# Gated delta-rule and S5 mixer block with gated feed-forward network

A Trainium2 kernel in Tile, and a series of changes to it. Each change is traced through the code, then its result is given.

The first phase projects four blocks of normalised tokens, each with 512 prompt columns, through `w_in`, runs the convolution, and the gated delta rule and S5 recurrences as generators, and stores their results in DRAM scratch. The second phase loads those results, mixes them, adds the residual and runs the feed-forward part, two blocks at a time. TensorE multiplies by the projection weights in split form, with high and low float32r parts held in `wh`, `wl` and the page tiles, and accumulates in PSUM; ScalarE and VectorE evacuate, while GpSimd takes some of the elementwise work. Generators in `qa`, `qb` and `tail` let the code interleave one block's elementwise work with another's matmuls. Tile derives every semaphore from tile accesses and hands out the slots of each tag, such as the 10 `tm` slots of `tm2`.

## The inputs

The reference program's inputs, by name, type and shape:

~~~text
x_prompt: float32 [1, 2048, 1024]
x_sample: float32 [8, 4, 1024]
state_s5_re: float32 [1, 8, 32, 64]
state_s5_im: float32 [1, 8, 32, 64]
state_gdn: float32 [1, 8, 4, 128, 128]
state_conv: float32 [1, 8, 3, 1536]
meta_tokens: float32 [16, 1024]
norm_mix_pre: float32 [1, 1024]
norm_mix_post: float32 [1, 1024]
norm_ffn_pre: float32 [1, 1024]
norm_ffn_post: float32 [1, 1024]
w_in: float32 [1, 1024, 4616]
s5_A_re: float32 [1, 32, 64]
s5_A_im: float32 [1, 32, 64]
s5_B_re: float32 [1, 32, 64, 16]
s5_B_im: float32 [1, 32, 64, 16]
s5_C_re: float32 [1, 32, 16, 64]
s5_C_im: float32 [1, 32, 16, 64]
s5_log_dt: float32 [1, 32]
s5_D: float32 [1, 512]
w_s5_glu_a: float32 [1, 512, 1024]
w_s5_glu_b: float32 [1, 512, 1024]
gdn_conv_w: float32 [1, 4, 1536]
gdn_A_log: float32 [1, 4]
gdn_dt_bias: float32 [1, 4]
gdn_norm: float32 [1, 128]
w_gdn_out: float32 [1, 512, 1024]
w_out: float32 [1, 1024, 1024]
w_ffn_gate: float32 [1, 1024, 2816]
w_ffn_up: float32 [1, 1024, 2816]
w_ffn_down: float32 [1, 2816, 1024]
~~~

## The kernel

This version passes the check below. Parts that the changes do not touch are left out, as marked.

~~~python
import math
from contextlib import ExitStack
import concourse.bass as bass
import concourse.tile as tile
from concourse import mybir
F32 = mybir.dt.float32
F32R = mybir.dt.float32r
I32 = mybir.dt.int32
BF16 = mybir.dt.bfloat16
AF = mybir.ActivationFunctionType
OP = mybir.AluOpType
PSUM = bass.MemoryType.PSUM
P = 128
D = 1024
NM = 16
SEQ = 2048
NB = 4
BLK = SEQ // NB
NSQ = 8
TS = 4
SMP = NSQ * TS
H = 4
FF = 2816
IN_W = 4616
EPS = 1e-6
C_U, C_Q, C_K, C_V, C_Z, C_AB, C_G = 0, 512, 1024, 1536, 2048, 2560, 2568
NL = (NM + SEQ) // 8
UW = NL + 16
YW = NL + 8
SPC = 64
QW = SPC + SEQ
XW = SEQ + SMP
MAGIC = 12582912.0
# ... lines 34 to 36 left out
PW = 560
CW = 592
def ap_of(t, off, dims):
    return bass.AP(tensor=t.tensor, offset=t.offset + off, ap=[list(d) for d in dims])
class Trunk:
    def __init__(self, ctx, tc, io, upto=99):
        self.ctx, self.tc, self.nc, self.io = ctx, tc, tc.nc, io
        self.upto = upto
    def scratch(self, name, shape):
        if name in self.io:
            return self.io[name]
        t = self.tc.dram_tile(list(shape), F32, name=name)
        return t if isinstance(t, bass.AP) else t[tuple(slice(None) for _ in shape)]
    def pool(self, name, bufs, stack=None, **kw):
        return (stack or self.ctx).enter_context(self.tc.tile_pool(name=name, bufs=bufs, **kw))
    def c2(self, name):
        return self.cv.tile([P, CW], F32, tag="c2", bufs=self.nc2, name=name)
    def g2(self, name):
        return self.gd.tile([P, H, P], F32, tag="g2", bufs=8, name=name)
    def rsqrt(self, out, x, mul, add, tag):
        nc, v = self.nc, self.nc.vector
        shp = list(x.shape)
        xx = self.small.tile(shp, F32, tag=f"rsx{tag}", name="rsx")
        t = self.small.tile(shp, F32, tag=f"rst{tag}", name="rst")
        ii = self.small.tile(shp, I32, tag=f"rsi{tag}", name="rsi")
        y = self.small.tile(shp, F32, tag=f"rsy{tag}", name="rsy")
# ... lines 63 to 70 left out
    def exp(self, out, x, tag):
        v = self.nc.vector
        shp = list(x.shape)
        n = self.small.tile(shp, F32, tag=f"exn{tag}", name="exn")
        r = self.small.tile(shp, F32, tag=f"exr{tag}", name="exr")
        e = self.small.tile(shp, I32, tag=f"exe{tag}", name="exe")
# ... lines 77 to 87 left out
    def wload(self, parts, eng=0):
        nc = self.nc
        raw = self.wp.tile([P, 1024], F32, tag="wr", bufs=self.wraw, name="wr")
        hi = self.wp.tile([P, 1024], F32R, tag="wh", bufs=self.wbufs, name="wh")
        lo = self.wp.tile([P, 1024], F32R, tag="wl", bufs=self.wbufs, name="wl")
        n = 0
        for src, c0, c1, a in parts:
            dst = raw[:, c0:c1]
            if a:
                dst = dst.rearrange("p (a m) -> p a m", a=a)
            nc.sync.dma_start(dst, src)
            n = max(n, c1)
        nc.scalar.activation(hi[:, :n], raw[:, :n], AF.Copy)
        c = n * 11 // 32
        nc.gpsimd.tensor_sub(lo[:, :c], raw[:, :c], hi[:, :c].bitcast(F32))
        nc.vector.tensor_sub(lo[:, c:n], raw[:, c:n], hi[:, c:n].bitcast(F32))
        return hi, lo
    def wcols(self, w, c0, m, k=D):
        n = w.shape[1]
        kt = k // P
        return ap_of(w, c0, [[n, P], [P * n, kt], [1, m]])
    def mm3(self, ps, wh, wl, xh, xl, first, last):
        t = self.nc.tensor
        t.matmul(ps, wh, xh, start=first, stop=False)
        t.matmul(ps, wh, xl, start=False, stop=False)
        t.matmul(ps, wl, xh, start=False, stop=last)
    def constants(self):
        nc = self.nc
        c = self.const = self.pool("const", 1)
        self.small = self.pool("small", 2)
        self.g_mix = c.tile([P, 8], F32, name="g_mix")
        nc.sync.dma_start(self.g_mix, ap_of(self.io["norm_mix_pre"], 0, [[1, P], [P, 8]]))
        jp = c.tile([P, P], I32, name="jp")
        nc.gpsimd.iota(jp, pattern=[[1, P]], base=0, channel_multiplier=-1)
        self.ident = c.tile([P, P], F32, name="ident")
        nc.vector.tensor_scalar(self.ident, jp, 0.0, None, op0=OP.is_equal)
        self.triu = c.tile([P, P], F32, name="triu")
        nc.vector.tensor_scalar(self.triu, jp, 0.0, None, op0=OP.is_ge)
        self.mlo = c.tile([P, P], F32, name="mlo")
        nc.vector.tensor_scalar(self.mlo, jp, 0.0, None, op0=OP.is_lt)
        self.perm = c.tile([P, P], F32, name="perm")
        perm = self.small.tile([P, P], F32, tag="permn", bufs=1, name="permn")
        nc.vector.tensor_scalar(self.perm, jp, 64.0, None, op0=OP.is_equal)
        nc.vector.tensor_scalar(perm, jp, -64.0, None, op0=OP.is_equal)
        nc.vector.tensor_sub(self.perm, self.perm, perm)
        self.ones = c.tile([P, P], F32, name="ones")
        nc.vector.memset(self.ones, 1.0)
    def gains(self):
        nc, c = self.nc, self.const
        def col(name, n):
            t = c.tile([P, n], F32, name="c_" + name)
            a = self.io[name]
            nc.sync.dma_start(t, ap_of(a, 0, [[1, P], [P, n]]))
            return t
        self.g_ffn = col("norm_ffn_pre", 8)
        self.g_gdn = col("gdn_norm", 1)
        self.cw = c.tile([P, 4, 12], F32, name="cw")
        nc.sync.dma_start(self.cw, ap_of(self.io["gdn_conv_w"], 0, [[1, P], [1536, 4], [P, 12]]))
        self.alog = c.tile([P, H], F32, name="alog")
        nc.sync.dma_start(self.alog, ap_of(self.io["gdn_A_log"], 0, [[0, P], [1, H]]))
        self.dtb = c.tile([P, H], F32, name="dtb")
        nc.sync.dma_start(self.dtb, ap_of(self.io["gdn_dt_bias"], 0, [[0, P], [1, H]]))
        self.nea = c.tile([P, H], F32, name="nea")
        self.exp(self.nea, self.alog, "h")
        nc.vector.tensor_scalar(self.nea, self.nea, -1.0, None, op0=OP.mult)
    def load_tokens(self, b, meta):
        nc, io = self.nc, self.io
        xp, xs, mt = io["x_prompt"], io["x_sample"], io["meta_tokens"]
        for i in range(5 if b == 0 else 4):
            t = self.tm.tile([P, D], F32, tag="tm", name="xt")
# ... lines 158 to 172 left out
    def rstd_of(self, tiles, tag):
        nc = self.nc
        n = len(tiles)
        ss = self.small.tile([P, 5], F32, tag="ss" + tag, name="ss")
        rs = self.small.tile([P, 5], F32, tag="rs" + tag, name="rs")
# ... lines 178 to 184 left out
    def to_features(self, tiles, gain, hi, lo, inplace):
# ... lines 186 to 188 left out
        for i, (t, r, c) in enumerate(tiles):
            y = t if inplace else self.tm.tile([P, D], F32, tag="tm", name="xn")
# ... lines 191 to 194 left out
        for k0 in range(0, 8, 2):
            ps = self.pt.tile([P, 2, 256], F32, tag="pt", name="pst")
# ... lines 197 to 206 left out
    def pairs(self, it):
        out = []
        for t in it:
            out.append(t)
            if len(out) == 2 or t[2] + t[1] >= BLK + SMP or (t[1] < P):
                yield out
                out = []
        if out:
            yield out
    def proj(self, ps, wh, wl, xh, xl, m, c0, c1, kts=8, koff=0, first=True, last=True):
        for i in range(kts):
            k = i
            a, b = wh[:, koff + i * m:koff + (i + 1) * m], wl[:, koff + i * m:koff + (i + 1) * m]
            self.mm3(ps, a, b, xh[k // 2][:, k % 2, c0:c1], xl[k // 2][:, k % 2, c0:c1],
                     first and i == 0, last and i == kts - 1)
    def p1_setup(self):
        nc, io = self.nc, self.io
        z = self.const.tile([P, 64], F32, name="zero")
        nc.vector.memset(z, 0.0)
        self.zero = z
        for m in range(4):
            for s, c in ((4, NL), (0, NL + 8)):
                nc.sync.dma_start(self.u_d[P * m:P * m + P, s:s + 4, c:c + 8],
                                  z[:, 0:32].rearrange("p (s n) -> p s n", s=4))
        for m in range(12):
            nc.sync.dma_start(ap_of(self.qkv_d, m * P * QW + NM, [[QW, P], [1, 16]]), z[:, 0:16])
        sts = []
        for i in range(2):
            st = self.tm.tile([P, D], F32, tag="tm", name="stc")[:24, :768]
            nc.sync.dma_start(st, io["state_conv"].rearrange("o b j w -> (o b j) w")[:, 768 * i:768 * i + 768])
            sts.append(st)
        self.stT = self.p1c.tile([P, 12, NSQ, 3], F32, name="stT")
        for m in range(12):
            ps = self.pt.tile([P, BLK], F32, tag="pt", name="pst")
            nc.tensor.transpose(ps[:, 0:24], sts[m // 6][:, m % 6 * P:(m % 6 + 1) * P], self.ident[:24, :24])
            nc.scalar.activation(self.stT[:, m].rearrange("p b j -> p (b j)"), ps[:, 0:24], AF.Copy)
        self.carry = [self.p1c.tile([P, 12, 3], F32, name=f"carry{i}") for i in range(2)]
        nc.vector.memset(self.carry[0], 0.0)
        self.cvo = self.p1c.tile([P, 12, 9, 3], F32, name="cvo")
    def colgroups(self, width):
        return [(0, width // 2), (width // 2, width)] if width > BLK else [(0, width)]
    def p1_u(self, b, m, xh, xl, w):
# ... lines 249 to 253 left out
        for c0, c1 in self.colgroups(width):
            ps = self.pm.tile([P, BLK], F32, tag="pm", name="psu")[:, :c1 - c0]
# ... lines 256 to 267 left out
    def p1_qkv(self, b, m, xh, xl, w_):
# ... lines 269 to 274 left out
        if b == 0:
            rs = self.small.tile([P, NSQ, 7], F32, tag="raws", bufs=2, name="raws")
            nc.vector.tensor_copy(rs[:, :, 0:3], self.stT[:, m])
        for c0, c1 in self.colgroups(width):
            ps = self.pm.tile([P, BLK], F32, tag="pm", name="psq")[:, :c1 - c0]
            self.proj(ps, *w_, xh, xl, P, c0, c1)
            e = min(c1, np_)
            nc.scalar.activation(raw[:, 3 + c0:3 + e], ps[:, :e - c0], AF.Copy)
            if e < c1:
                nc.scalar.activation(rs[:, :, 3:7], ps[:, e - c0:].rearrange("p (b t) -> p b t", t=4), AF.Copy)
        if b < NB - 1:
            nc.vector.tensor_copy(self.carry[(b + 1) % 2][:, m], raw[:, np_:np_ + 3])
        else:
            nc.vector.tensor_copy(self.cvo[:, m, 0], raw[:, np_:np_ + 3])
        y = self.c2("cy")
        t = self.c2("ct")
        w = [self.cw[:, j, m:m + 1] for j in range(4)]
        yp = y[:, :np_]
        nc.vector.tensor_scalar(yp, raw[:, 0:np_], w[0], None, op0=OP.mult)
        for j in range(1, 4):
            nc.vector.scalar_tensor_tensor(yp, raw[:, j:j + np_], w[j], yp, op0=OP.mult, op1=OP.add)
        tot = np_
        if b == 0:
            nc.vector.tensor_copy(self.cvo[:, m, 1:9], rs[:, :, 4:7])
            tot = np_ + SMP
            ys = y[:, np_:tot].rearrange("p (b t) -> p b t", t=4)
            nc.vector.tensor_scalar(ys, rs[:, :, 0:4], w[0], None, op0=OP.mult)
            for j in range(1, 4):
                nc.vector.scalar_tensor_tensor(ys, rs[:, :, j:j + 4], w[j], ys, op0=OP.mult, op1=OP.add)
        nc.scalar.activation(t[:, :tot], y[:, :tot], AF.Tanh, scale=0.5)
        nc.vector.scalar_tensor_tensor(y[:, :tot], t[:, :tot], 1.0, y[:, :tot], op0=OP.add, op1=OP.mult)
        r0 = m * P * QW
        if b == 0:
            nc.sync.dma_start(ap_of(self.qkv_d, r0, [[QW, P], [1, NM]]), y[:, 0:NM])
            nc.sync.dma_start(ap_of(self.qkv_d, r0 + 32, [[QW, P], [1, SMP]]), y[:, np_:tot])
            nc.sync.dma_start(ap_of(self.qkv_d, r0 + SPC, [[QW, P], [1, BLK]]), y[:, NM:np_])
        else:
            nc.sync.dma_start(ap_of(self.qkv_d, r0 + SPC + b * BLK, [[QW, P], [1, BLK]]), y[:, :BLK])
    def gdn_setup(self):
        nc, c = self.nc, self.const
        ii = c.tile([SPC, SPC], I32, name="ii")
        ip = c.tile([SPC, 1], I32, name="ip")
        idf = c.tile([SPC, SPC], F32, name="idf")
        idp = c.tile([SPC, 1], F32, name="idp")
        nc.gpsimd.iota(ii, pattern=[[1, SPC]], base=0, channel_multiplier=0)
        nc.gpsimd.iota(ip, pattern=[[0, 1]], base=0, channel_multiplier=1)
        for t, o, by_col in ((ii, idf, True), (ip, idp, False)):
            for a, sh in ((0, 4), (32, 2)):
                sl = (slice(None), slice(a, a + 32)) if by_col else (slice(a, a + 32), slice(None))
                nc.vector.tensor_scalar(t[sl], t[sl], sh, None, op0=OP.logical_shift_right)
            nc.vector.tensor_copy(o, t)
        self.seg = c.tile([SPC, SPC], F32, name="seg")
        nc.vector.tensor_scalar(self.seg, idf, idp[:, 0:1], None, op0=OP.is_equal)
        self.triu_s = c.tile([SPC, SPC], F32, name="triu_s")
        nc.vector.tensor_mul(self.triu_s, self.seg, self.triu[:SPC, :SPC])
        self.mlo_s = c.tile([SPC, SPC], F32, name="mlo_s")
        nc.vector.tensor_mul(self.mlo_s, self.seg, self.mlo[:SPC, :SPC])
        for nm in ("gc", "beta", "egc", "ekd", "egl", "c1", "cv_", "gg"):
            setattr(self, nm, c.tile([P, 17, H], F32, name="k_" + nm))
        self.egls = c.tile([P, NSQ, H], F32, name="egls")
        raw = c.tile([P, 8, 8], F32, name="abr")
        self.abh = c.tile([P, 64], F32R, name="abh")
        self.abl = c.tile([P, 64], F32R, name="abl")
        nc.sync.dma_start(raw, self.wcols(self.w_in, C_AB, 8))
        r = raw.rearrange("p a b -> p (a b)")
        nc.scalar.activation(self.abh, r, AF.Copy)
        nc.vector.tensor_sub(self.abl, r, self.abh.bitcast(F32))
        self.U = [self.gd.tile([P, H, P], F32, name=f"U{i}") for i in range(2)]
        self.T6 = [self.gd.tile([SPC, H, SPC], F32, name=f"T6{i}") for i in range(2)]
        for u in self.U + self.T6:
            nc.gpsimd.memset(u, 0.0)
        self.S = [self.gd.tile([P, H, P], F32, name=f"S{i}") for i in range(2)]
    def chunks(self, b):
        out = [(0, SPC, 0)] if b == 0 else []
        return out + [(1 + 4 * b + i, P, SPC + BLK * b + P * i) for i in range(4)]
    def p1_ab(self, b, xh, xl):
# ... lines 351 to 353 left out
        for c0, c1 in self.colgroups(width):
            ps = self.pm.tile([P, BLK], F32, tag="pm", name="psa")[:8, :c1 - c0]
# ... lines 356 to 360 left out
        x = self.small.tile([P, 5, 8], F32, tag="abx", bufs=2, name="abx")
        pt = self.pt.tile([P, BLK], F32, tag="pt", name="pst")
# ... lines 363 to 375 left out
        new = lambda nm: self.small.tile(sh, F32, tag="gn" + nm, bufs=1, name="gn" + nm)[:, :n]
# ... lines 377 to 394 left out
        pt = self.pt.tile([P, BLK], F32, tag="pt", name="pst")
# ... lines 396 to 401 left out
        if b == 0:
# ... lines 403 to 410 left out
            gs = self.small.tile([SPC, NSQ, H], F32, tag="gs", bufs=1, name="gs")
# ... lines 412 to 415 left out
            ge = self.small.tile([P, 32], F32, tag="ge", bufs=1, name="ge")
# ... lines 417 to 430 left out
    def decay_load(self, ci, n):
        e = self.g2("E")[:n, :, :n]
        self.nc.sync.dma_start(e, ap_of(self.gct_d, ci * H * P, [[0, n], [P, H], [1, n]]))
        return e
    def decay(self, e, ci, n, lower):
        nc = self.nc
        for h in range(H):
            nc.vector.tensor_scalar(e[:, h], e[:, h], self.gc[:n, ci, h:h + 1], 0.0,
                                    op0=OP.subtract, op1=OP.max if lower else OP.min)
        nc.scalar.activation(e, e, AF.Exp, scale=-1.0 if lower else 1.0)
    def gdn_alpha(self, b):
# ... lines 442 to 445 left out
        ssk = self.small.tile([P, 5, H], F32, tag="ssk", bufs=1, name="ssk")
        v.memset(ssk, 1.0)
        zs = []
        for i, (ci, nt, c0) in enumerate(ch):
# ... lines 450 to 454 left out
            ps = self.gp.tile([P, H, P], F32, tag="gp", name="psk")[:nt, :, :nt]
            for h in range(H):
                nc.tensor.matmul(ps[:, h], kT[:, h], kT[:, h], start=True, stop=True)
            dj = self.gd.tile([P, P], F32, tag="dj", bufs=1, name="dj")[:nt, :nt]
# ... lines 459 to 463 left out
            rk = self.small.tile([P, H], F32, tag="rk", name="rk")
            rb = self.small.tile([P, H], F32, tag="rb", name="rb")
# ... lines 466 to 475 left out
    def gdn_beta(self, chunks, v):
        nc = self.nc
        m = self.tm.tile([P, D], F32, tag="tm", name="bm").rearrange("p (a b) -> p a b", a=32)
        t = self.tm.tile([P, D], F32, tag="tm", name="bt").rearrange("p (a b) -> p a b", a=32)
        w = self.gd.tile([P, 256], F32, tag="bw", bufs=1, name="bw")
# ... lines 481 to 508 left out
    def gdn_loads(self, ci, c0):
        nc = self.nc
        n = SPC if ci == 0 else P
        T = self.gd.tile([P, H, 32], F32, tag="T32", bufs=2, name="T32")[:n]
        nc.sync.dma_start(T, ap_of(self.t_d, ci * H * 4096, [[32, n], [4096, H], [1, 32]]))
        M = None
        if ci:
            M = self.g2("M")
            nc.sync.dma_start(M, self.m_d[ci])
        e = self.decay_load(ci, n)
        x = self.gd.tile([P, 8, P], F32, tag="kq", bufs=2, name="kq")[:, :, :n]
# ... lines 520 to 523 left out
    def gdn_gamma(self, ci, T, M):
# ... lines 525 to 527 left out
        U = self.U[ci % 2]
        V = self.gd.tile([P, H, 32], F32, tag="U32", bufs=1, name="U32")[:n]
# ... lines 530 to 534 left out
        px = self.gp.tile([P, H, P], F32, tag="gp", name="px")
        X = self.gd.tile([P, H, 32], F32, tag="X", bufs=1, name="X")
# ... lines 537 to 541 left out
        po = self.gp.tile([P, H, P], F32, tag="gp", name="po")
# ... lines 543 to 552 left out
        px = self.gp.tile([P, H, P], F32, tag="gp", name="px")
        X2 = self.gd.tile([SPC, H, SPC], F32, tag="X2", bufs=1, name="X2")
# ... lines 555 to 557 left out
        po = self.gp.tile([P, H, P], F32, tag="gp", name="po")
# ... lines 559 to 562 left out
    def bc(self, coef, ci, n):
        return coef[:n, ci, :, None].to_broadcast([n, H, P])
    def gdn_prep(self, ci, T, M, e, x, xv):
# ... lines 566 to 568 left out
        U = self.gdn_gamma(ci, T, M)
        msk = (self.triu_s if ci == 0 else self.triu)[:, None, :].to_broadcast([n, H, n])
        nc.gpsimd.tensor_tensor(e, e, msk, op=OP.mult)
        kp = self.gp.tile([P, H, P], F32, tag="gp", name="kp")[:n]
# ... lines 573 to 576 left out
        vp = self.gp.tile([P, H, P], F32, tag="gp", name="vp")[:n]
# ... lines 578 to 581 left out
        pq = self.gp.tile([P, H, P], F32, tag="gp", name="pq")[:n, :, :n]
# ... lines 583 to 588 left out
    def q_norm(self, sq, n):
        nc = self.nc
        pn = self.gp.tile([P, H, P], F32, tag="gp", name="pn")[:n, 0, 0:H]
        for h in range(H):
            nc.tensor.matmul(pn[:, h:h + 1], sq[:, h], self.ones[:, 0:1], start=True, stop=True)
        qn = self.small.tile([P, H], F32, tag="qn", bufs=2, name="qn")[:n]
        nc.vector.tensor_copy(qn, pn)
        return qn
    def o_out(self, o, sq, n, lo, hi, col):
        nc, v = self.nc, self.nc.vector
        ss = self.small.tile([P, H], F32, tag="oss", name="oss")
        rs = self.small.tile([P, H], F32, tag="ors", name="ors")
        k2 = self.small.tile([P, H], F32, tag="ok2", name="ok2")
        j = self.gd.tile([P, P], F32, tag="oj", bufs=1, name="oj")
        r = slice(lo, hi)
        qn = self.q_norm(sq, n)
        for h in range(H):
            nc.scalar.activation(j[r], o[r, h], AF.Square, accum_out=ss[r, h:h + 1])
        v.tensor_scalar(k2[r], qn[r], EPS * P, 4 * EPS * EPS * P, op0=OP.mult, op1=OP.add)
        v.scalar_tensor_tensor(ss[r], ss[r], 1.0 / P, k2[r], op0=OP.mult, op1=OP.add)
        self.rsqrt(rs[r], ss[r], 1.0, 0.0, "o")
        v.tensor_tensor(o[r], o[r], rs[r, :, None].to_broadcast([hi - lo, H, P]), op=OP.mult)
        pT = self.gp.tile([P, H, P], F32, tag="gp", name="pT")
        w = hi - lo
        for h in range(H):
            nc.tensor.transpose(pT[:, h, :w], o[r, h], self.ident[r, r])
        oT = self.g2("oT")
        nc.scalar.activation(oT[:, :, :w], pT[:, :, :w], AF.Copy)
        nc.sync.dma_start(ap_of(self.on_d, col, [[SEQ + SMP, P], [P * (SEQ + SMP), H], [1, w]]), oT[:, :, :w])
    def gdn_chunk(self, ci, c0):
# ... lines 619 to 624 left out
        pk = self.gp.tile([P, H, P], F32, tag="gp", name="pk")
# ... lines 626 to 630 left out
        pv = self.gp.tile([P, H, P], F32, tag="gp", name="pv")
# ... lines 632 to 635 left out
        pS = self.gp.tile([P, H, P], F32, tag="gp", name="pS")
# ... lines 637 to 641 left out
        pq = self.gp.tile([P, H, P], F32, tag="gp", name="pqs")
# ... lines 643 to 645 left out
        po = self.gp.tile([P, H, P], F32, tag="gp", name="pqv")
# ... lines 647 to 653 left out
    def gdn_special(self):
# ... lines 655 to 659 left out
        R = slice(32, SPC)
        pk = self.gp.tile([P, H, P], F32, tag="gp", name="pks")
        def load_S(h):
            s8 = self.tm.tile([P, D], F32, tag="tm", name="Ss").rearrange("p (b d) -> p b d", b=NSQ)
            nc.sync.dma_start(s8, io["state_gdn"].rearrange("o b h k v -> (o h) k b v")[h])
            return s8
        nxt = load_S(0)
        for h in range(H):
            s8, nxt = nxt, (load_S(h + 1) if h < H - 1 else None)
            yield
            for q in range(NSQ):
                c = 32 + 4 * q
                rhs = x[:, h:h + 5:4, c:c + 4]
                nc.tensor.matmul(pk[:, h, 8 * q:8 * q + 8], s8[:, q], rhs, start=True, stop=True)
        ks = self.gd.tile([P, H, 2, 32], F32, tag="X2", bufs=1, name="ks")
        for h in range(H):
            nc.scalar.activation(ks[:, h].rearrange("p a (q t) -> p a q t", t=4),
                                 pk[:, h, 0:64].rearrange("p (q a t) -> p a q t", a=2, t=4), AF.Copy)
        pt = self.gp.tile([P, H, P], F32, tag="gp", name="pkt")
        po = self.gp.tile([P, H, P], F32, tag="gp", name="pqt")
        for h in range(H):
            nc.tensor.matmul(pt[R, h], ks[:, h, 1], self.ident, start=True, stop=True)
            nc.tensor.matmul(po[R, h], ks[:, h, 0], self.ident, start=True, stop=True)
        r = self.g2("r")[:SPC]
# ... lines 684 to 688 left out
        pv = self.gp.tile([P, H, P], F32, tag="gp", name="pv")[:SPC]
# ... lines 690 to 693 left out
        pS = self.gp.tile([P, H, P], F32, tag="gp", name="pS")
# ... lines 695 to 697 left out
        po = self.gp.tile([P, H, P], F32, tag="gp", name="pqv")
# ... lines 699 to 701 left out
        for h in range(H):
            vm = self.tm.tile([P, D], F32, tag="tm", name="vm").rearrange("p (q d) -> p q d", q=NSQ)
            v.tensor_tensor(vm[R], vt[R, h:h + 1].to_broadcast([32, NSQ, P]),
                            self.seg[R, 32:SPC:4, None].to_broadcast([32, NSQ, P]), op=OP.mult)
            s8 = load_S(h)
            for q0 in (0, 4):
                pS = self.gp.tile([P, H, P], F32, tag="gp", name="pSs")
                nc.tensor.matmul(pS.rearrange("p a b -> p (a b)"), kd[R, h],
                                 vm[R, q0:q0 + 4].rearrange("p a b -> p (a b)"), start=True, stop=True)
                for q in range(q0, q0 + 4):
                    v.scalar_tensor_tensor(s8[:, q], s8[:, q], self.egls[:, q, h:h + 1], pS[:, q - q0],
                                           op0=OP.mult, op1=OP.add)
            nc.sync.dma_start(io["s_gdn"].rearrange("o b h k v -> (o h) k b v")[h], s8)
            yield
        yield
        self.o_out(o, sq, SPC, 32, SPC, SEQ)
    def s5_setup(self):
        nc, v, gp, io = self.nc, self.nc.vector, self.nc.gpsimd, self.io
        c = self.const
        G = 32
        tmp = self.c2("s5a")
        sm = lambda i: tmp[:, 32 * i:32 * i + 32]
        lam = self.c2("lam")[:32, :256]
        for i, nm in enumerate(("s5_A_re", "s5_A_im")):
            for k in range(2):
                nc.sync.dma_start(lam[:, P * i + 64 * k:P * i + 64 * k + 64], io[nm].rearrange("o g p -> (o g) p"))
        lr, li, dt, th, ld, mg, ar, ai, nr, t1, t2, t3 = [sm(i) for i in range(12)]
        for i, d in enumerate((lr, li)):
            ps = self.pt.tile([P, BLK], F32, tag="pt", name="pst")
            nc.tensor.transpose(ps[:, 0:32], lam[:, P * i:P * i + P], self.ident[:32, :32])
            v.tensor_copy(d, ps[:, 0:32])
        nc.sync.dma_start(ld, ap_of(io["s5_log_dt"], 0, [[0, P], [1, G]]))
# ... lines 734 to 737 left out
        self.rr = c.tile([P, G], F32, name="rr")
# ... lines 739 to 741 left out
        TWO_PI = 2.0 * math.pi
# ... lines 743 to 747 left out
        self.hpi = c.tile([P, 1], F32, name="hpi")
# ... lines 749 to 758 left out
        fr_ = self.small.tile([P, 16], F32R, tag="s5fr", bufs=1, name="s5fr")
        v.tensor_copy(fr_, f2)
        v.tensor_copy(f2h, fr_.bitcast(F32))
        v.tensor_sub(f2l, f2, f2h)
        nnt = self.c2("s5n")
        nn = nnt[:, :NL]
        ni = nnt.bitcast(I32)[:, NL:2 * NL]
        gp.iota(ni, pattern=[[1, NL]], base=0, channel_multiplier=0)
        v.tensor_copy(nn, ni)
        yield
        for q0 in range(0, G // 2, 3):
            sets = []
            for q in range(q0, min(q0 + 3, G // 2)):
                cs = self.c2("rcs")[:, :2 * NL].rearrange("p (k n) -> p k n", k=2)
                b, a = cs[:, 0], cs[:, 1]
                v.tensor_scalar(a, nn, f2h[:, q:q + 1], None, op0=OP.mult)
                v.tensor_scalar(b, a, MAGIC, -MAGIC, op0=OP.add, op1=OP.add)
                gp.tensor_sub(a, a, b)
                v.scalar_tensor_tensor(a, nn, f2l[:, q:q + 1], a, op0=OP.mult, op1=OP.add)
                v.tensor_scalar(b, a, MAGIC, -MAGIC, op0=OP.add, op1=OP.add)
                gp.tensor_sub(a, a, b)
                v.scalar_tensor_tensor(b, a, -1.0, a, op0=OP.mult, op1=OP.max)
                sets.append((q, cs))
                yield
            if q0 == 0:
                nc.scalar.activation(ai, th, AF.Sin)
                nc.scalar.activation(ar, t1, AF.Sin, scale=-1.0, bias=self.hpi[:, 0:1])
            for q, cs in sets:
                nc.scalar.activation(cs[:, 1], cs[:, 1], AF.Sin, scale=TWO_PI)
                nc.scalar.activation(cs[:, 0], cs[:, 0], AF.Sin, scale=-TWO_PI, bias=self.hpi[:, 0:1])
            for q, cs in sets:
                nc.sync.dma_start(self.cs_d[2 * q:2 * q + 2].rearrange("g p k n -> (g p) k n"), cs)
# ... lines 791 to 809 left out
        self.a4r = c.tile([P, G], F32, name="a4r")
        self.a4i = c.tile([P, G], F32, name="a4i")
# ... lines 812 to 834 left out
        for hf in range(2):
# ... lines 836 to 853 left out
            BS = g16(bt, 1)
# ... lines 855 to 857 left out
            CR, CI = g16(cc, 0), g16(cc, 1)
            for nm, dst in (("s5_C_re", CR), ("s5_C_im", CI)):
# ... lines 860 to 862 left out
                ps = self.pt.tile([P, BLK], F32, tag="pt", name="pst")
# ... lines 864 to 867 left out
            for g0 in range(h0, h0 + 16, 4):
# ... lines 869 to 885 left out
                V = f4(self.c2("V"), 9)
                outer(V, (CR, CI), (R1, R2), "-", 0, 9)
                nc.sync.dma_start(self.wv_d[gs, :, 2].rearrange("g p (t c) -> p g t c", c=16), V[:, :, 1:9])
                ps = self.pt.tile([P, BLK], F32, tag="pt", name="pst")
# ... lines 890 to 892 left out
                K = self.tm.tile([P, D], F32, tag="tm", name="s5k")[:16].rearrange("p (g k) -> p g k", g=4)
                gp.memset(K[:, :, 0:P], 0.0)
                nc.scalar.activation(K[:, :, P:256], ps[:16].rearrange("p (g k) -> p g k", g=4), AF.Copy)
                dg = self.small.tile([16, 64], F32, tag="s5dg", bufs=1, name="dg").rearrange("p (g k) -> p g k", g=4)
# ... lines 897 to 907 left out
                W = f4(self.c2("W"), 8)
                outer(W, (BR, BI), (W1, W2), "+", 0, 8)
                ps = self.pt.tile([P, BLK], F32, tag="pt", name="pst")
                for i in range(4):
                    nc.tensor.transpose(ps[:, P * i:P * i + P], W[:, i].rearrange("p t c -> p (t c)"), self.ident)
                Wo = self.tm.tile([P, D], F32, tag="tm", name="s5w").rearrange("p (g k m) -> p g k m", g=4, k=2)
# ... lines 914 to 919 left out
    def s5_states(self):
        nc, io = self.nc, self.io
        t = self.p1c.tile([P, 864], F32, name="s5h")
# ... lines 923 to 927 left out
        for i in range(2):
# ... lines 929 to 931 left out
            ps = self.pt.tile([P, BLK], F32, tag="pt", name="pst")
# ... lines 933 to 935 left out
    def s5_load(self, g):
        nc = self.nc
        U = self.c2("U")[:, :UW]
# ... lines 939 to 941 left out
        T = self.gd.tile([P, P], F32, tag="T", bufs=3, name="T")
# ... lines 943 to 947 left out
    def s5_state(self, g, U, wv, T, cs):
        nc, v, gp = self.nc, self.nc.vector, self.nc.gpsimd
        pw = self.gp.tile([P, BLK], F32, tag="gp", name="pw")
        nc.tensor.matmul(pw[:, :UW], wv[:, 0], U, start=True, stop=True)
        pw2 = self.gp.tile([P, BLK], F32, tag="gp", name="pw2")
# ... lines 953 to 968 left out
    def s5_out(self, g, U, wv, T, z):
        nc, v = self.nc, self.nc.vector
        py = self.gp.tile([P, BLK], F32, tag="gp", name="py")[:, :YW]
# ... lines 972 to 983 left out
    def s5_finish(self):
        nc, v, io = self.nc, self.nc.vector, self.io
        ps = self.pt.tile([P, BLK], F32, tag="pt", name="pst")
        nc.tensor.matmul(ps[:, 0:32], self.perm, self.glast, start=True, stop=True)
        hf = self.small.tile([P, 2, 32], F32, tag="s5hf", bufs=1, name="hf")
# ... lines 989 to 991 left out
        ps = self.pt.tile([P, BLK], F32, tag="pt", name="pst")
# ... lines 993 to 1002 left out
        ps = self.pt.tile([P, BLK], F32, tag="pt", name="pst")
# ... lines 1004 to 1012 left out
    def p1_gate(self, b, m, xh, xl, w):
# ... lines 1014 to 1017 left out
        for c0, c1 in self.colgroups(width):
            ps = self.pm.tile([P, BLK], F32, tag="pm", name="psg")[:, :c1 - c0]
# ... lines 1020 to 1029 left out
    def load_cols(self, dst, src, row, b):
        nc = self.nc
        nc.sync.dma_start(dst[:, 0:BLK], ap_of(src, row * XW + b * BLK, [[XW, P], [1, BLK]]))
        if b == 0:
            nc.sync.dma_start(dst[:, BLK:BLK + SMP], ap_of(src, row * XW + SEQ, [[XW, P], [1, SMP]]))
    def split(self, x, hi, lo, scale):
        self.nc.scalar.activation(hi, x, AF.Copy, scale=scale)
        self.nc.vector.scalar_tensor_tensor(lo, x, scale, hi.bitcast(F32), op0=OP.mult, op1=OP.subtract)
    def pages(self, n):
        new = lambda nm: [self.pg.tile([P, 2, PW], F32R, tag="pg", name=nm) for _ in range(n)]
        return new("pgh"), new("pgl")
    def rows_out(self, hs, ls, acc, tiles, wu, first):
        nc = self.nc
        for (a, r, c0) in acc:
            for half in range(2):
                cs = slice(BLK * half, BLK * half + BLK)
                ps = self.pm.tile([P, BLK], F32, tag="pm", name="psr")[:r]
                n = len(wu)
                for k, (wh, wl) in enumerate(wu):
                    h, l = hs[:, k, c0:c0 + r], ls[:, k, c0:c0 + r]
                    nc.tensor.matmul(ps, h, wh[:, cs], start=k == 0, stop=False)
                    nc.tensor.matmul(ps, h, wl[:, cs], start=False, stop=False)
                    nc.tensor.matmul(ps, l, wh[:, cs], start=False, stop=k == n - 1)
                if first:
                    nc.scalar.activation(a[:r, cs], ps, AF.Copy)
                else:
                    nc.vector.tensor_add(a[:r, cs], a[:r, cs], ps)
    def p2_prep(self, b):
        nc, v = self.nc, self.nc.vector
        width = BLK + SMP if b == 0 else BLK
        oh, ol = self.pages(2)
        for h in range(H):
            o, z = self.c2("on"), self.c2("zz")
            self.load_cols(o, self.on_d, h * P, b)
            self.load_cols(z, self.zg_d, h * P, b)
            v.scalar_tensor_tensor(o[:, :width], o[:, :width], self.g_gdn[:, 0:1], z[:, :width],
                                   op0=OP.mult, op1=OP.mult)
            self.split(o[:, :width], oh[h // 2][:, h % 2, :width], ol[h // 2][:, h % 2, :width], 0.5)
        sh, sl = self.pages(2)
        for m in range(4):
            y = self.c2("ys")
            n0 = 2 + 64 * b
            rows = self.y_d[P * m:P * m + P]
            nc.sync.dma_start(y[:, 0:BLK].rearrange("p (j n) -> p j n", j=8), rows[:, :, n0:n0 + 64])
            if b == 0:
                nc.sync.dma_start(y[:, BLK:BLK + SMP].rearrange("p (j n) -> p j n", j=4), rows[:, 0:4, NL:YW])
            for c0, c1, j in ((0, BLK, 8), (BLK, BLK + SMP, 4)):
                if c0 >= width:
                    continue
                vw = lambda t: t.rearrange("p (n j) -> p n j", j=j)
                self.split(y[:, c0:c1].rearrange("p (j n) -> p n j", j=j),
                           vw(sh[m // 2][:, m % 2, c0:c1]), vw(sl[m // 2][:, m % 2, c0:c1]), 0.5)
        return oh, ol, sh, sl
    def p2_mix(self, b, prep, tail, nxt):
# ... lines 1084 to 1087 left out
        acc = [(self.tm.tile([P, D], F32, tag="tm", name="acc"), P, P * i) for i in range(4)]
        if b == 0:
            acc.append((self.tm.tile([P, D], F32, tag="tm", name="acc"), SMP, BLK))
        for part in range(4):
# ... lines 1092 to 1094 left out
            mh = self.pg.tile([P, 2, PW], F32R, tag="pg", name="mh")
            ml = self.pg.tile([P, 2, PW], F32R, tag="pg", name="ml")
            for q in range(2):
# ... lines 1098 to 1101 left out
                for c0, c1 in cgs:
                    w = c1 - c0
                    cl = slice(c0, c1)
                    def prod(wt, xh, xl, nm):
                        ps = self.pm.tile([P, BLK], F32, tag="pm", name=nm)[:, :w]
                        for k in range(4):
                            ks = slice(256 * k + P * q, 256 * k + P * q + P)
                            self.mm3(ps, wt[0][:, ks], wt[1][:, ks], xh[k // 2][:, k % 2, cl],
                                     xl[k // 2][:, k % 2, cl], k == 0, k == 3)
                        return ps
                    psb = prod(gb, sh, sl, "psgb")
                    tg = self.c2("tg")[:, :w]
                    nc.scalar.activation(tg, psb, AF.Tanh, scale=0.5)
                    psa = prod(ga, sh, sl, "psga")
                    v.scalar_tensor_tensor(tg, tg, 1.0, psa, op0=OP.add, op1=OP.mult)
# ... lines 1117 to 1121 left out
            self.drain(tail)
            if part == 2 and nxt is not None:
                prep = self.p2_prep(nxt)
            wu = [self.wload([(ap_of(self.w_o, (2 * part + q) * P * D, [[D, P], [1, D]]), 0, D, 0)]) for q in range(2)]
            self.rows_out(mh, ml, acc, None, wu, part == 0)
        return acc, prep
    def p2_tail(self, b, acc, fh, fl):
        nc, v, io = self.nc, self.nc.vector, self.io
        for grp in self.pairs(acc):
            rs = self.rstd_of(grp, "m")
            for i, (a, r, c) in enumerate(grp):
                x = self.tm.tile([P, D], F32, tag="tm", name="xr")
                src = io["x_prompt"] if c < BLK else io["x_sample"]
                nc.sync.dma_start(x[:r], ap_of(src, (BLK * b + c) * D if c < BLK else 0, [[D, r], [1, D]]))
                v.scalar_tensor_tensor(a[:r], a[:r], rs[:r, i:i + 1], self.r_post[:r], op0=OP.mult, op1=OP.mult)
                nc.gpsimd.tensor_add(a[:r], a[:r], x[:r])
                nc.sync.dma_start(self.x2_d[self.row(b, c):self.row(b, c) + r], a[:r])
            self.to_features(grp, self.g_ffn, fh, fl, False)
            yield
    def row(self, b, c):
        return BLK * b + c if c < BLK else SEQ
    def p2_ffn(self, fs, tail, nxt):
        nc, v, io = self.nc, self.nc.vector, self.io
        prep = None
        accs = [[(self.tm.tile([P, D], F32, tag="tm", name="facc"), r, c) for r, c in tl] for _, _, _, tl in fs]
        for part in range(FF // 256):
            hs = [(self.pg.tile([P, 2, PW], F32R, tag="pg", name="hdh"),
                   self.pg.tile([P, 2, PW], F32R, tag="pg", name="hdl")) for _ in fs]
            for q in range(2):
# ... lines 1151 to 1153 left out
                for (b, fh, fl, _), (hh, hl) in zip(fs, hs):
                    for c0, c1 in self.colgroups(BLK + SMP if b == 0 else BLK):
                        w = c1 - c0
                        psg = self.pm.tile([P, BLK], F32, tag="pm", name="psfg")[:, :w]
                        self.proj(psg, wg[0], wg[1], fh, fl, P, c0, c1)
                        psu = self.pm.tile([P, BLK], F32, tag="pm", name="psfu")[:, :w]
# ... lines 1160 to 1172 left out
    def p2_end(self, bs, accs):
        nc, v, io = self.nc, self.nc.vector, self.io
        for b, acc in zip(bs, accs):
            for grp in self.pairs(acc):
                rs = self.rstd_of(grp, "f")
                for i, (a, r, c) in enumerate(grp):
                    x = self.tm.tile([P, D], F32, tag="tm", name="x2")
# ... lines 1180 to 1188 left out
    def conv_out(self):
        nc, io = self.nc, self.io
        for i in range(2):
            co = self.tm.tile([P, D], F32, tag="tm", name="co")[:27, :768]
            for m0 in range(6 * i, 6 * i + 6, 3):
                ps = self.pt.tile([P, BLK], F32, tag="pt", name="pst")
# ... lines 1195 to 1201 left out
    def run(self):
        nc, io = self.nc, self.io
        flat = lambda n: io[n].rearrange("o k n -> (o k) n")
        self.w_in, self.w_ga, self.w_gb = flat("w_in"), flat("w_s5_glu_a"), flat("w_s5_glu_b")
        self.w_go, self.w_o = flat("w_gdn_out"), flat("w_out")
        self.w_fg, self.w_fu, self.w_fd = flat("w_ffn_gate"), flat("w_ffn_up"), flat("w_ffn_down")
        G = 32
        for nm, shape in (("m_d", (17, P, H, P)), ("t_d", (17, H, 4, 32, 32)), ("on_d", (512, XW)),
                          ("zg_d", (20 * P, XW)), ("tt_d", (G, P, P)), ("wv_d", (G, P, 4, P)),
                          ("cs_d", (G, 64, 2, NL)), ("y_d", (G * 16, 8, YW)), ("x2_d", (XW, D)),
                          ("u_d", (G * 16, 8, UW)), ("qkv_d", (1536, QW)), ("gct_d", (17, H, P))):
            setattr(self, nm, self.scratch(nm, shape))
        self.pt = self.pool("pt", 1, space=PSUM)
        self.constants()
        with ExitStack() as ph:
            self.nc2, self.wbufs, self.wraw = 11, 2, 2
            self.wp = self.pool("wp", 1, ph)
            self.gd = self.pool("gd", 1, ph)
            self.p1c = self.pool("p1c", 1, ph)
            self.pga = self.pool("pga", 8, ph)
            self.pgb = self.pool("pgb", 8, ph)
            self.tm = self.pool("tm", 4, ph)
            self.cv = self.pool("cv", 2, ph)
            self.pm = self.pool("pm", 4, ph, space=PSUM)
            self.gp = self.pool("gp", 3, ph, space=PSUM)
            self.qa, self.qb = [], [self.s5_setup()]
            for p in range(2):
                self.p1(p)
            self.drain(self.qb)
            self.drain(self.qa)
        with ExitStack() as ph:
            self.nc2, self.wbufs, self.wraw = 7, 3, 2
            kw = dict(reuse_waits="tile")
            self.wp = self.pool("wp2", 1, ph, **kw)
            rows = self.pool("rows", 1, ph, **kw)
            self.tm = self.pool("tm2", 10, ph, **kw)
            self.cv = self.pool("cv2", 2, ph, **kw)
            self.pg = self.pool("pg", 20, ph, **kw)
            self.pm = self.pool("pm2", 7, ph, space=PSUM, **kw)
            self.r_post, self.r_fpost = [self.row_gain(rows, n) for n in ("norm_mix_post", "norm_ffn_post")]
            prep, tail = self.p2_prep(0), []
            for p in range(2):
                fs = []
                for b in (2 * p, 2 * p + 1):
                    acc, prep = self.p2_mix(b, prep, tail, b + 1 if b % 2 == 0 else None)
                    self.drain(tail)
                    fh, fl = self.pages(4)
                    fs.append((b, fh, fl, [(r, c) for _, r, c in acc]))
                    tail.append(self.p2_tail(b, acc, fh, fl))
                prep, end = self.p2_ffn(fs, tail, 2 if p == 0 else None)
                tail.append(end)
            self.drain(tail)
    def row_gain(self, pool, name):
        t = pool.tile([P, D], F32, name="r_" + name)
        self.nc.sync.dma_start(t, ap_of(self.io[name], 0, [[0, P], [1, D]]))
        return t
    def step(self, q, n):
        while q and n > 0:
            try:
                next(q[0])
                n -= 1
            except StopIteration:
                q.pop(0)
    def drain(self, q):
        self.step(q, 1 << 30)
    def deltas(self, b):
        for ci, nt, c0 in self.chunks(b):
            yield from (self.gdn_special() if ci == 0 else self.gdn_chunk(ci, c0))
            yield
# ... lines 1271 to 1292 left out
    def p1(self, p):
        xs = {}
        for b, pool in ((2 * p, self.pga), (2 * p + 1, self.pgb)):
            w = BLK if b % 2 else PW
            new = lambda nm: [pool.tile([P, 2, w], F32R, tag="pg", name=nm) for _ in range(4)]
# ... lines 1298 to 1306 left out
        qkv = lambda a, e: [("qkv", m) for m in range(a, e)]
        units = qkv(4, 8) + [("ab", 0)]
        gates = [("gate", m) for m in range(20)]
        units = (u if p else []) + units + qkv(0, 4) + qkv(8, 12) + gates + ([] if p else u)
        for i, (kind, m) in enumerate(units):
            if kind != "ab":
                c0 = {"u": C_U + m * P, "qkv": C_Q + m * P,
                      "gate": C_Z + m * P if m < 4 else C_G + (m - 4) * P}[kind]
                w = self.wload([(self.wcols(self.w_in, c0, P), 0, 1024, 8)])
            for b, (xh, xl) in xs.items():
                if kind == "u":
                    self.p1_u(b, m, xh, xl, w)
                elif kind == "gate":
                    self.p1_gate(b, m, xh, xl, w)
                elif kind == "ab":
                    self.p1_ab(b, xh, xl)
                else:
# ... lines 1324 to 1335 left out
INS = ["x_prompt", "x_sample", "state_s5_re", "state_s5_im", "state_gdn", "state_conv", "meta_tokens",
# ... lines 1337 to 1340 left out
OUTS = [("y_prompt", (1, 2048, 1024)), ("y_sample", (8, 4, 1024)),
# ... lines 1342 to 1345 left out
def trunk(tc, io, upto=99):
    with ExitStack() as ctx:
        Trunk(ctx, tc, io, upto).run()
def kernel(**inputs):
# ... lines 1350 to 1354 left out
    for name in INS:
        a = np.ascontiguousarray(inputs[name])
        arrays[name] = a
        io[name] = nc.dram_tensor(name, a.shape, mybir.dt.from_np(a.dtype), kind="ExternalInput").ap()
    for name, shape in OUTS:
        io[name] = nc.dram_tensor(name, shape, F32, kind="ExternalOutput").ap()
# ... lines 1361 to 1365 left out
~~~

## The check

Each version is built for the chip and then run in the instruction-level simulator with its race detector on. The run must end, and the outputs must be finite and agree with the reference within bounds. A version can fail by a data race (a PSUM bank conflict among them), a semaphore race, a deadlock, NaN or inf, wrong values, a read of memory that it has not written, or a refusal by the build. The simulator fills memory that was never written with NaN and refuses most reads of bytes that still belong to an earlier tile. Tile gives a tile its slot at its first write; tiles of one tag take their slots in the order in which the code first writes them, while other ready work may be reordered; a deadlock over slots is found when the kernel is built.

## Change 1, to the kernel above

~~~diff
--- before.py
+++ after.py
@@ -1119,7 +1119,7 @@
                     v.scalar_tensor_tensor(tb[:, cl], tb[:, cl], 1.0, pso, op0=OP.add, op1=OP.mult)
                     v.scalar_tensor_tensor(tb[:, cl], tb[:, cl], 2.0, ta[:, cl], op0=OP.mult, op1=OP.add)
                     self.split(tb[:, cl], mh[:, q, cl], ml[:, q, cl], 0.25)
-            self.drain(tail)
+            self.step(tail, 1)
             if part == 2 and nxt is not None:
                 prep = self.p2_prep(nxt)
             wu = [self.wload([(ap_of(self.w_o, (2 * part + q) * P * D, [[D, P], [1, D]]), 0, D, 0)]) for q in range(2)]
~~~

The change makes each part of `p2_mix` advance `tail` by one step before `rows_out`, where it previously ran `tail` to its end. Two things are to be checked: whether `fh` and `fl` are fully written before `p2_ffn` reads them, and whether the `tm` slots that the `acc` tiles need at their first write in `rows_out` can be released without work issued later.

`run` still calls `self.drain(tail)` after every `p2_mix`, ahead of `fh, fl = self.pages(4)` and `tail.append(self.p2_tail(b, acc, fh, fl))`. Block 2p's `to_features` calls are therefore issued before `p2_ffn`, which receives a list of one unstarted generator, block 2p+1's, and is itself unedited. Block 2p's writes of `fh` and `fl` still come before `p2_ffn`, and block 2p+1's keep their place in it.

`tm2` has 10 slots. For p = 0, `accs` in `p2_ffn` holds 5 + 4 = 9 `facc` tiles, and `p2_end` works through them by `for grp in self.pairs(acc)`. Block 2's `p2_mix` starts with that generator in `tail`. Its part 0 takes one step, one group of two tiles if `p2_end` yields once a group as `p2_tail` does, so 7 `facc` keep slots. `rows_out` then first writes 4 `acc` tiles: three fill 7 + 3 = 10, and the fourth waits.

Those three `acc` stay, since parts 1 to 3 add to them. The seven `facc` need later groups, which load `x2` tiles, also tag `tm`, traced after this `rows_out`. First writes of one tag keep code order, so `x2` waits behind the fourth `acc`, `facc` behind `x2`, and that `acc` behind `facc`.

Verdict: it deadlocks.

Result: the version deadlocked.

~~~text
DeadlockException: Deadlock detected!
Tile acc_22234 (needed by I-22461, InstActivation from kernel.py::1054) is waiting for a slot of tag 'tm' of pool 'tm2' (bufs=10); all of that tag's slots are held by acc_22231, acc_22232, acc_22233, facc_16198, facc_16199, facc_16200, facc_16201, facc_16202, facc_16203, facc_16204.
Tile wh_23273 (needed by I-23276, InstActivation from kernel.py::100) is waiting for a slot of tag 'wh' (without tag= or offset=, a tile's tag is its name) of pool 'wp2' (bufs=3); all of that tag's slots are held by wh_23144, wh_23151, wh_23266.
Tile wr_23484 (needed by I-23487, InstDMACopy from kernel.py::98) is waiting for a slot of tag 'wr' (without tag= or offset=, a tile's tag is its name) of pool 'wp2' (bufs=2); all of that tag's slots are held by wr_23272, wr_23279.
[cut]
~~~

## Change 2, to the kernel above

~~~diff
--- before.py
+++ after.py
@@ -119,7 +119,7 @@
         nc.sync.dma_start(self.g_mix, ap_of(self.io["norm_mix_pre"], 0, [[1, P], [P, 8]]))
         jp = c.tile([P, P], I32, name="jp")
         nc.gpsimd.iota(jp, pattern=[[1, P]], base=0, channel_multiplier=-1)
-        self.ident = c.tile([P, P], F32, name="ident")
+        self.ident = self.const.tile([P, P], F32, name="ident")
         nc.vector.tensor_scalar(self.ident, jp, 0.0, None, op0=OP.is_equal)
         self.triu = c.tile([P, P], F32, name="triu")
         nc.vector.tensor_scalar(self.triu, jp, 0.0, None, op0=OP.is_ge)
@@ -133,9 +133,9 @@
         self.ones = c.tile([P, P], F32, name="ones")
         nc.vector.memset(self.ones, 1.0)
     def gains(self):
-        nc, c = self.nc, self.const
+        nc, c = self.nc, self.p1c
         def col(name, n):
-            t = c.tile([P, n], F32, name="c_" + name)
+            t = self.const.tile([P, n], F32, name="c_" + name)
             a = self.io[name]
             nc.sync.dma_start(t, ap_of(a, 0, [[1, P], [P, n]]))
             return t
~~~

The change allocates `cw`, `alog`, `dtb` and `nea` from `p1c`, while `ident` and the `col` tiles name `self.const` directly. Two things are to be checked: whether `p1c` is open whenever `gains` runs and the four moved tiles are read only while it stays open, and whether `ident`, `g_ffn` and `g_gdn` remain allocated through their last reads in the second phase.

In `run`, the methods called ahead of the first `with` are `scratch`, `self.pool` and `self.constants()`, whose bodies call no `gains`. `p1c` is opened in that block before `self.p1(p)`, and `p2_prep(0)`, which in the second phase only `self.pool` and `row_gain` calls precede, already reads `self.g_gdn`, which `gains` sets. `gains` thus runs with `p1c` open. `cw` is read by `p1_qkv`, a unit of `p1`, and `alog` by `self.exp(self.nea, self.alog, "h")` in `gains`. `dtb` and `nea` are per-head parameters of the delta rule, whose `ab` unit is called from `p1`. That path ends in `o_out`, which stores to `on_d`, and `self.drain(self.qa)` stands inside the same `with`. The second phase takes the result from DRAM through `load_cols`, so the four tiles are finished by then.

`self.const` comes from `self.pool("const", 1)` with no stack argument, so it is entered on `self.ctx`, which closes only when `trunk` ends. In `constants`, `c` is that same pool, so `ident` keeps its home. `col` names it too, so `g_gdn` in `p2_prep` and `g_ffn` in `p2_tail` stay allocated.

Verdict: it passes the check.

Result: the version passed the check.

## Change 3, to the kernel above

~~~diff
--- before.py
+++ after.py
@@ -221,7 +221,7 @@
                      first and i == 0, last and i == kts - 1)
     def p1_setup(self):
         nc, io = self.nc, self.io
-        z = self.const.tile([P, 64], F32, name="zero")
+        z = self.p1c.tile([P, 64], F32, name="zero")
         nc.vector.memset(z, 0.0)
         self.zero = z
         for m in range(4):
@@ -290,7 +290,7 @@
         t = self.c2("ct")
         w = [self.cw[:, j, m:m + 1] for j in range(4)]
         yp = y[:, :np_]
-        nc.vector.tensor_scalar(yp, raw[:, 0:np_], w[0], None, op0=OP.mult)
+        nc.scalar.activation(yp, raw[:, 0:np_], AF.Copy, scale=w[0])
         for j in range(1, 4):
             nc.vector.scalar_tensor_tensor(yp, raw[:, j:j + np_], w[j], yp, op0=OP.mult, op1=OP.add)
         tot = np_
~~~

The change allocates `zero` from `p1c` and computes the first prompt convolution tap in `p1_qkv` with a ScalarE copy scaled by `w[0]`. Two things are to be checked: whether every read of `zero` falls while `p1c` is open, and whether the scaled copy gives each partition of `yp` its own tap's product before the VectorE accumulation reads it.

`p1_setup` allocates `z`, fills it with `nc.vector.memset(z, 0.0)`, and reads it in 4 × 2 = 8 DMAs into `u_d` and 12 into `qkv_d`. The same function later takes `stT`, `carry` and `cvo` from `self.p1c`, so the pool is open there, and no other printed line reads `self.zero`. A tile's release depends on all its accessors, so the 20 transfers finish before its 256 bytes per partition can be reused. Both pools are open in the first phase, so its space total is unchanged.

`cw` is [P, 4, 12], loaded with partition step 1, tap step 1536 and block step 128, so `w[0]` is a [P, 1] column holding tap 0 of channel 128m + p. The Trainium skill's ScalarE page gives `func(scale * in + bias)` and allows a per-partition pointer as scale. Each partition of `yp` therefore gets its own tap times `raw[:, 0:np_]`, computed in fp32.

The three `scalar_tensor_tensor` calls read `yp` on VectorE, and Tile orders them behind the ScalarE write by a semaphore. `cy` is still first written before `ct`, so the order in tag `c2` stands.

Verdict: it passes the check.

Result: the version passed the check.
